# Addressing and prefetch of the next layer's low-rank (lora) weight tiles on the sync queue at the layer boundary

A Trainium2 kernel in raw Bass, reviewed for correctness before it was run.

## The reference

~~~python
import math
import jax, jax.numpy as jnp
from jax import lax
import numpy as np
D_MODEL = 1024
BATCH = 1
SEQ = 512
DEPTH = 2
DEC_BATCH = 8
DEC_SEQ = 4
PAST_LEN = 4096
PAGE_SIZE = 128
BR_W = D_MODEL // 2
N_BRANCH = 3
A_HD = 64
A_HEADS = BR_W // A_HD
LORA_W = 64
LORA_A = 64
LORA_G = 128
A_COLS = 3 * BR_W + LORA_W + LORA_A + LORA_G
B_HD = 128
B_HEADS = BR_W // B_HD
C_HD = 128
C_HEADS = BR_W // C_HD
B_COLS = 4 * BR_W
C_COLS = 4 * BR_W
GATE_COLS = N_BRANCH * D_MODEL
IN_COLS = A_COLS + B_COLS + C_COLS + GATE_COLS
D_FF = ((8 * D_MODEL // 3 + 255) // 256) * 256
CHUNK = 64
RMS_EPS = 1e-6
RWKV_GN_EPS = 64e-5
GN_EPS = 1e-5
F_FLOOR = 1e-30
ROPE_BASE = 10000.0
kernel_name = "hybrid_rwkv7_retnet_hgrn2_step"
def _rmsnorm(x, g):
    xf = x.astype(jnp.float32)
    y = xf * lax.rsqrt(jnp.mean(xf * xf, axis=-1, keepdims=True) + RMS_EPS)
    return (y * g.astype(jnp.float32)).astype(x.dtype)
def _heads(x, n_heads):
    return x.reshape(x.shape[:-1] + (n_heads, x.shape[-1] // n_heads))
def _head_groupnorm(o, eps):
    mu = jnp.mean(o, axis=-1, keepdims=True)
    var = jnp.mean(jnp.square(o - mu), axis=-1, keepdims=True)
    return (o - mu) * lax.rsqrt(var + eps)
def _head_rmsnorm(o, eps):
    return o * lax.rsqrt(jnp.mean(o * o, axis=-1, keepdims=True) + eps)
def _rope(x, pos):
    half = x.shape[-1] // 2
    inv = ROPE_BASE ** (-jnp.arange(half, dtype=jnp.float32) / half)
    ang = pos.astype(jnp.float32)[:, None] * inv[None, :]
    cos = jnp.cos(ang)[None, :, None, :]
    sin = jnp.sin(ang)[None, :, None, :]
    x1, x2 = x[..., :half], x[..., half:]
    return jnp.concatenate([x1 * cos - x2 * sin, x1 * sin + x2 * cos], axis=-1)
def _rwkv7(u, u_prev, s0, mu, w0, w2, a0, a2, g2, k_k, k_a, r_k, ln_w, ln_b):
    f32 = jnp.float32
    B, T, _ = u.shape
    u = u.astype(f32)
    shifted = jnp.concatenate([u_prev.astype(f32)[:, None], u[:, :-1]], axis=1)
    xm = u + mu * (shifted - u)
    cuts = [BR_W, 2 * BR_W, 3 * BR_W, 3 * BR_W + LORA_W, 3 * BR_W + LORA_W + LORA_A]
    r, k, v, wl, al, gl = jnp.split(xm, cuts, axis=-1)
    log_w = -jax.nn.softplus(-(w0 + jnp.tanh(wl) @ w2)) - 0.5
    decay = jnp.exp(-jnp.exp(log_w))
    a = jax.nn.sigmoid(a0 + al @ a2)
    g = jax.nn.sigmoid(gl) @ g2
    kk = _heads(k * k_k, A_HEADS)
    kk = kk / jnp.maximum(jnp.sqrt(jnp.sum(kk * kk, axis=-1, keepdims=True)), 1e-12)
    k = k * (1.0 + (a - 1.0) * k_a)
    r_h, k_h, v_h = _heads(r, A_HEADS), _heads(k, A_HEADS), _heads(v, A_HEADS)
    w_h, a_h = _heads(decay, A_HEADS), _heads(a, A_HEADS)
    def step(S, inp):
        r_t, k_t, v_t, w_t, kk_t, a_t = inp
        sa = jnp.einsum('bhvk,bhk->bhv', S, -kk_t)
        S = (S * w_t[:, :, None, :] + sa[..., :, None] * (kk_t * a_t)[..., None, :]
             + v_t[..., :, None] * k_t[..., None, :])
        return S, jnp.einsum('bhvk,bhk->bhv', S, r_t)
    xs = tuple(jnp.moveaxis(t, 1, 0) for t in (r_h, k_h, v_h, w_h, kk, a_h))
    s_end, o = lax.scan(step, s0.astype(f32), xs)
    o = jnp.moveaxis(o, 0, 1)
    o = _head_groupnorm(o, RWKV_GN_EPS) * _heads(ln_w, A_HEADS) + _heads(ln_b, A_HEADS)
    o = o + jnp.sum(r_h * k_h * _heads(r_k, A_HEADS), axis=-1, keepdims=True) * v_h
    return o.reshape(B, T, BR_W) * g, u[:, -1], s_end
def _retention(q, k, v, s0, log_gamma):
    B, T, H, N = q.shape
    C = math.gcd(T, CHUNK)
    n = T // C
    chunks = lambda t: t.reshape(B, n, C, H, t.shape[-1]).transpose(1, 0, 3, 2, 4)
    idx = jnp.arange(C, dtype=jnp.float32)
    diff = idx[:, None] - idx[None, :]
    lg = log_gamma[:, None, None]
    causal = (diff >= 0).astype(jnp.float32)
    intra = jnp.exp(lg * jnp.maximum(diff, 0.0)) * causal
    q_dec = jnp.exp(log_gamma[:, None] * (idx + 1.0))
    k_dec = jnp.exp(log_gamma[:, None] * (C - 1.0 - idx))
    s_dec = jnp.exp(log_gamma * C)
    def step(S, inp):
        qc, kc, vc = inp
        scores = jnp.einsum('bhtd,bhsd->bhts', qc, kc) * intra
        o = (jnp.einsum('bhts,bhsv->bhtv', scores, vc)
             + jnp.einsum('bhtd,bhdv->bhtv', qc * q_dec[..., None], S))
        S = S * s_dec[:, None, None] + jnp.einsum('bhsd,bhsv->bhdv', kc * k_dec[..., None], vc)
        return S, o
    S, o = lax.scan(step, s0, (chunks(q), chunks(k), chunks(v)))
    return o.transpose(1, 0, 3, 2, 4).reshape(B, T, H, N), S
def _hgrn2(q, lf, k, v, s0):
    B, T, H, N = q.shape
    C = math.gcd(T, CHUNK)
    n = T // C
    chunks = lambda t: t.reshape(B, n, C, H, N).transpose(1, 0, 3, 2, 4)
    mask = jnp.tril(jnp.ones((C, C), dtype=jnp.float32))[None, None, :, :, None]
    def step(S, inp):
        qc, lfc, kc, vc = inp
        b = jnp.cumsum(lfc, axis=2)
        rel = jnp.minimum(b[:, :, :, None, :] - b[:, :, None, :, :], 0.0)
        scores = jnp.einsum('bhtd,bhsd,bhtsd->bhts', qc, kc, jnp.exp(rel) * mask)
        o = (jnp.einsum('bhts,bhsv->bhtv', scores, vc)
             + jnp.einsum('bhtd,bhdv->bhtv', qc * jnp.exp(b), S))
        b_last = b[:, :, -1:, :]
        S = (S * jnp.exp(b_last)[:, :, 0, :, None]
             + jnp.einsum('bhsd,bhsv->bhdv', kc * jnp.exp(b_last - b), vc))
        return S, o
    S, o = lax.scan(step, s0, (chunks(q), chunks(lf), chunks(k), chunks(v)))
    return o.transpose(1, 0, 3, 2, 4).reshape(B, T, H, N), S
def _layer(x, pos, shift, wkv, ret, hg, lb, log_gamma, P):
    f32 = jnp.float32
    B, T, _ = x.shape
    h = _rmsnorm(x, P['norm_mix'])
    u = h @ P['w_in']
    u_a, u_b, u_c, u_g = jnp.split(u, [A_COLS, A_COLS + B_COLS, A_COLS + B_COLS + C_COLS], axis=-1)
    o_a, shift_new, wkv_new = _rwkv7(u_a, shift, wkv, P['rwkv_mu'], P['rwkv_w0'], P['rwkv_w2'],
                                     P['rwkv_a0'], P['rwkv_a2'], P['rwkv_g2'], P['rwkv_kk'],
                                     P['rwkv_ka'], P['rwkv_rk'], P['rwkv_ln_w'], P['rwkv_ln_b'])
    qb, kb, vb, gb = jnp.split(u_b.astype(f32), 4, axis=-1)
    qb = _rope(_heads(qb, B_HEADS), pos)
    kb = _rope(_heads(kb, B_HEADS), pos) * (B_HD ** -0.5)
    ob, ret_new = _retention(qb, kb, _heads(vb, B_HEADS), ret.astype(f32), log_gamma)
    ob = _head_groupnorm(ob, GN_EPS).reshape(B, T, BR_W) * P['ret_gn'] * jax.nn.silu(gb)
    qc, fc, ic, gc = jnp.split(u_c.astype(f32), 4, axis=-1)
    sig_f = jax.nn.sigmoid(fc)
    f_gate = lb + (1.0 - lb) * sig_f
    lf = jnp.log(jnp.maximum(f_gate, F_FLOOR))
    kc = (1.0 - lb) * (1.0 - sig_f)
    oc, hg_new = _hgrn2(_heads(qc, C_HEADS), _heads(lf, C_HEADS), _heads(kc, C_HEADS),
                        _heads(ic, C_HEADS), hg.astype(f32))
    oc = _head_rmsnorm(oc, GN_EPS).reshape(B, T, BR_W) * P['hgrn_gn'] * jax.nn.silu(gc)
    o = jnp.stack([o_a, ob, oc], axis=2).astype(x.dtype)
    p = jnp.einsum('btcw,cwd->btcd', o, P['w_branch'])
    gates = jax.nn.sigmoid(u_g.reshape(B, T, N_BRANCH, D_MODEL))
    m = jnp.sum(gates * p, axis=2)
    x = x + (m @ P['w_out']).astype(x.dtype)
    h2 = _rmsnorm(x, P['norm_ffn'])
    gt, up = jnp.split(h2 @ P['w_ffn_in'], 2, axis=-1)
    x = x + ((jax.nn.silu(gt) * up) @ P['w_ffn_out']).astype(x.dtype)
    dt = x.dtype
    return x, shift_new.astype(dt), wkv_new.astype(dt), ret_new.astype(dt), hg_new.astype(dt)
def setup_inputs(seed: int = 0) -> dict:
    key = jax.random.key(seed)
    ks = iter(jax.random.split(key, 32))
    nrm = lambda shape, s: jax.random.normal(next(ks), shape, jnp.float32) * s
    return {
        "x_prompt": nrm((BATCH, SEQ, D_MODEL), 1.0),
        "x_sample": nrm((DEC_BATCH, DEC_SEQ, D_MODEL), 1.0),
        "state_rwkv_shift": nrm((DEPTH, DEC_BATCH, A_COLS), 1.0),
        "state_rwkv_wkv": nrm((DEPTH, DEC_BATCH, A_HEADS, A_HD, A_HD), 0.3),
        "state_ret": nrm((DEPTH, DEC_BATCH, B_HEADS, B_HD, B_HD), 0.3),
        "state_hgrn": nrm((DEPTH, DEC_BATCH, C_HEADS, C_HD, C_HD), 0.3),
        "norm_mix": 1.0 + nrm((DEPTH, D_MODEL), 0.02),
        "w_in": nrm((DEPTH, D_MODEL, IN_COLS), D_MODEL ** -0.5),
        "rwkv_mu": jax.random.uniform(next(ks), (DEPTH, A_COLS), jnp.float32),
        "rwkv_w0": jax.random.uniform(next(ks), (DEPTH, BR_W), jnp.float32, -6.0, -1.0),
        "rwkv_w2": nrm((DEPTH, LORA_W, BR_W), 0.5 * LORA_W ** -0.5),
        "rwkv_a0": nrm((DEPTH, BR_W), 0.1),
        "rwkv_a2": nrm((DEPTH, LORA_A, BR_W), LORA_A ** -0.5),
        "rwkv_g2": nrm((DEPTH, LORA_G, BR_W), LORA_G ** -0.5),
        "rwkv_kk": 0.85 + nrm((DEPTH, BR_W), 0.02),
        "rwkv_ka": 1.0 + nrm((DEPTH, BR_W), 0.02),
        "rwkv_rk": nrm((DEPTH, BR_W), 0.1),
        "rwkv_ln_w": 1.0 + nrm((DEPTH, BR_W), 0.02),
        "rwkv_ln_b": nrm((DEPTH, BR_W), 0.02),
        "ret_gn": 1.0 + nrm((DEPTH, BR_W), 0.02),
        "hgrn_lb": nrm((DEPTH, BR_W), 1.0),
        "hgrn_gn": 1.0 + nrm((DEPTH, BR_W), 0.02),
        "w_branch": nrm((DEPTH, N_BRANCH, BR_W, D_MODEL), BR_W ** -0.5),
        "w_out": nrm((DEPTH, D_MODEL, D_MODEL), D_MODEL ** -0.5),
        "norm_ffn": 1.0 + nrm((DEPTH, D_MODEL), 0.02),
        "w_ffn_in": nrm((DEPTH, D_MODEL, 2 * D_FF), D_MODEL ** -0.5),
        "w_ffn_out": nrm((DEPTH, D_FF, D_MODEL), D_FF ** -0.5),
        "norm_final": 1.0 + nrm((D_MODEL,), 0.02),
    }
def reference(x_prompt, x_sample, state_rwkv_shift, state_rwkv_wkv, state_ret, state_hgrn,
              norm_mix, w_in, rwkv_mu, rwkv_w0, rwkv_w2, rwkv_a0, rwkv_a2, rwkv_g2, rwkv_kk,
              rwkv_ka, rwkv_rk, rwkv_ln_w, rwkv_ln_b, ret_gn, hgrn_lb, hgrn_gn, w_branch, w_out,
              norm_ffn, w_ffn_in, w_ffn_out, norm_final):
    f32 = jnp.float32
    sm = jax.nn.softmax(hgrn_lb.astype(f32), axis=0)
    lower = jnp.cumsum(sm, axis=0) - sm[0:1]
    log_gamma = jnp.log(1.0 - 2.0 ** (-5.0 - jnp.arange(B_HEADS, dtype=f32)))
    pos_p = jnp.arange(x_prompt.shape[1], dtype=jnp.int32)
    pos_s = PAST_LEN + jnp.arange(x_sample.shape[1], dtype=jnp.int32)
    bp = x_prompt.shape[0]
    dt = x_prompt.dtype
    z_shift = jnp.zeros((bp, A_COLS), dt)
    z_wkv = jnp.zeros((bp, A_HEADS, A_HD, A_HD), dt)
    z_ret = jnp.zeros((bp, B_HEADS, B_HD, B_HD), dt)
    z_hg = jnp.zeros((bp, C_HEADS, C_HD, C_HD), dt)
    xp, xs = x_prompt, x_sample
    sp, wp, rp, hp, ss, ws, rs, hs = [], [], [], [], [], [], [], []
    for l in range(DEPTH):
        P = {
            'norm_mix': norm_mix[l], 'w_in': w_in[l], 'rwkv_mu': rwkv_mu[l],
            'rwkv_w0': rwkv_w0[l], 'rwkv_w2': rwkv_w2[l], 'rwkv_a0': rwkv_a0[l],
            'rwkv_a2': rwkv_a2[l], 'rwkv_g2': rwkv_g2[l], 'rwkv_kk': rwkv_kk[l],
            'rwkv_ka': rwkv_ka[l], 'rwkv_rk': rwkv_rk[l], 'rwkv_ln_w': rwkv_ln_w[l],
            'rwkv_ln_b': rwkv_ln_b[l], 'ret_gn': ret_gn[l], 'hgrn_gn': hgrn_gn[l],
            'w_branch': w_branch[l], 'w_out': w_out[l], 'norm_ffn': norm_ffn[l],
            'w_ffn_in': w_ffn_in[l], 'w_ffn_out': w_ffn_out[l],
        }
        xp, a1, a2, a3, a4 = _layer(xp, pos_p, z_shift, z_wkv, z_ret, z_hg, lower[l], log_gamma, P)
        xs, b1, b2, b3, b4 = _layer(xs, pos_s, state_rwkv_shift[l], state_rwkv_wkv[l],
                                    state_ret[l], state_hgrn[l], lower[l], log_gamma, P)
        sp.append(a1); wp.append(a2); rp.append(a3); hp.append(a4)
        ss.append(b1); ws.append(b2); rs.append(b3); hs.append(b4)
    y_prompt = _rmsnorm(xp, norm_final)
    y_sample = _rmsnorm(xs, norm_final)
    return (y_prompt, y_sample, jnp.stack(sp), jnp.stack(wp), jnp.stack(rp), jnp.stack(hp),
            jnp.stack(ss), jnp.stack(ws), jnp.stack(rs), jnp.stack(hs))
_drawn_inputs = setup_inputs
def setup_inputs(seed=0):
    import zlib
    import numpy as np
    out = dict(_drawn_inputs(seed))
    spreads = {}
    factors = {'rwkv_ln_w': 6.6,
     'rwkv_ln_b': 6.302,
     'ret_gn': 5.977,
     'hgrn_gn': 5.64,
     'norm_ffn': 2.704,
     'norm_final': 3.098}
    for name, (base, spread) in spreads.items():
        noise = np.random.default_rng([zlib.crc32(name.encode()), seed]).standard_normal(out[name].shape)
        drawn = base * np.exp(spread * noise) if base else spread * noise
        out[name] = __import__('jax').numpy.asarray(drawn.astype(out[name].dtype))
    for name, factor in factors.items():
        out[name] = (out[name] * factor).astype(out[name].dtype)
    return out
~~~

## The kernel before

This version gave wrong values:

~~~text
output 0 (1, 512, 1024): relative error 2.084e-01 (under 2e-2 is asked for); farthest at (0, 1, 314): 0.3587256073951721 for 4.029197692871094
output 1 (8, 4, 1024): relative error 1.900e-01 (under 2e-2 is asked for); farthest at (6, 1, 555): 1.693235158920288 for -1.3047007322311401
output 2 (2, 1, 1792): relative error 3.622e-01 (under 2e-2 is asked for); farthest at (1, 0, 1673): 2.370267629623413 for -2.4400627613067627
output 3 (2, 1, 8, 64, 64): relative error 3.428e-01 (under 2e-2 is asked for); farthest at (1, 0, 1, 8, 28): 2.8221468925476074 for -2.7755236625671387
output 4 (2, 1, 4, 128, 128): relative error 8.814e-06 (under 2e-2 is asked for); farthest at (0, 0, 3, 2, 27): -1.388676404953003 for -1.388759970664978
output 5 (2, 1, 4, 128, 128): relative error 4.728e-06 (under 2e-2 is asked for); farthest at (1, 0, 0, 45, 122): 0.7421746253967285 for 0.7421528100967407
output 6 (2, 8, 1792): relative error 3.740e-01 (under 2e-2 is asked for); farthest at (1, 1, 1747): -3.2484638690948486 for 1.7530648708343506
output 7 (2, 8, 8, 64, 64): relative error 2.909e-01 (under 2e-2 is asked for); farthest at (1, 3, 6, 57, 43): -8.033720970153809 for -3.669448137283325
output 8 (2, 8, 4, 128, 128): relative error 2.092e-05 (under 2e-2 is asked for); farthest at (1, 1, 0, 66, 18): 0.020766746252775192 for 0.021064922213554382
output 9 (2, 8, 4, 128, 128): relative error 1.327e-05 (under 2e-2 is asked for); farthest at (1, 4, 2, 58, 125): 0.7162487506866455 for 0.7163481116294861
~~~

Parts that the change does not touch are left out, as marked.

~~~python
from contextlib import ExitStack
import concourse.bass as bass
from concourse import mybir
import math
import numpy as np
F32 = mybir.dt.float32
F32R = mybir.dt.float32r
ACT = mybir.ActivationFunctionType
ALU = mybir.AluOpType
P = 128
D = 1024
KD = D // P
SEQ, DEC_B, DEC_T = 512, 8, 4
DEC = DEC_B * DEC_T
TOK = SEQ + DEC
HT = TOK // 2
DEPTH, STAGES = 2, 4
HD = 64
NC = TOK // HD + 1
TOKP = NC * HD
C = 128
BR_W = 512
FF_T = 22
GROUPS, PER = 3, 3
UPW = 1 + SEQ + DEC_B * (1 + DEC_T)
RING = 4
DECAY = math.exp(-0.5)
LN_SCALE = 2.0 ** 20
(MU_R, MU_K, MU_V, W0, A0, KK, KA, RK, LN_W, LN_B, RET_GN, HG_GN, LB0, LB1) = range(14)
N_PAR = 14
KA1, LOW, OML = 14, 15, 16
X_READY = 2 * KD + 1
LEVELS = [1, 2, 4, 8, 16, 32, 64]
# ... lines 34 to 51 left out
GR = range(GROUPS)
SMALL_A = ([f"{n}{g}" for g in GR for n in ("score", "tok")] + [f"L{g}" for g in GR] + ["B_vt"]
# ... lines 54 to 56 left out
B_AND_C = ["B_sc", "B_kt", "A_var", "C_sc0", "B_kv", "C_sc1", "B_dkv", "C_sc2", "C_sc3", "C_sc4", "B_mean", "C_sc5",
           "B_var", "C_sc6", "C_sc7", "C_kt", "C_kv", "C_dkv", "C_var"]
Q_JOBS = ["zw", "za", "zg", "ss"] + SMALL_A + B_AND_C
P_HEAD = [("B0", 1), ("B1", 0), ("G0", 1), ("B2", 0), ("B3", 1), ("C0", 0), ("C1", 1), ("C2", 0), ("A_out", 1), ("C3", 0)]
NEXT = ["N0", "N1", "N2"]
PROJ = ["B0", "B1", "G0", "B2", "B3"]
FILL = {"stage": ["C0", "C1", "C2", "C3", "G1", "N0", "G2", "N1", "G3", "N2", "G4"],
        "last": ["C0", "C1", "C2", "C3", "G1", "G2", "G3", "G4", "G5", "G6", "G7", "G8"]}
P_TAIL = {"stage": [("G1", 0), ("N0", 1), ("G2", 0), ("B_out", 1), ("N1", 1), ("G3", 0), ("N2", 1), ("G4", 0), ("C_out", 1)],
          "last": [("G1", 0), ("G2", 1), ("G3", 0), ("B_out", 1), ("G4", 1), ("G5", 0), ("G6", 1), ("G7", 0), ("C_out", 1), ("G8", 1)]}
GATES = {"stage": 5, "last": 9}
N_GATES = 3 * KD
# ... lines 69 to 73 left out
MERGE = [f"b{u}{c}" for u in range(2) for c in range(3)]
PSUM_TURNS = Turns([
    ("norm1", 1, [("sum", "Q0")]),
    ("lora", 1, [("t0", "P0"), ("t1", "P1")]),
    ("first", 1, [("N0", "P0"), ("N1", "P1"), ("N2", "Q1")]),
    ("stage", STAGES - 1, stage_jobs("stage")),
# ... lines 80 to 86 left out
LATER_SLOTS = [
# ... lines 88 to 92 left out
RING_TURNS = Turns([
    ("lora", 1, [("t0", 0), ("t1", 1)]),
    ("first", 1, [("N0", 2), ("N1", 3), ("N2", 0)]),
    ("stage", STAGES - 1, [(n, (i + 1) % RING) for i, n in enumerate(tiles_of("stage"))]),
# ... lines 97 to 99 left out
USED_TURNS = Turns(LATER_SLOTS)
FIRST_FOUR = (("lora", "t0"), ("lora", "t1"), ("first", "N0"), ("first", "N1"))
# ... lines 102 to 104 left out
SPLIT_HERE = ("lora", "first", "stage", "last")
SPLIT_TURNS = Turns([
    ("lora", 1, in_halves(["t0", "t1"], 0)),
    ("first", 1, in_halves(NEXT, 2)),
    ("stage", STAGES - 1, in_halves(tiles_of("stage"), 5)),
# ... lines 110 to 115 left out
ROWS = {"H1": 0, "O": KD, "M": KD + 12, "H2": 2 * KD + 12, "FF": 3 * KD + 12}
ROWS_N = 3 * KD + 12 + 2 * FF_T
PRODUCTS = """par shift_diff shout xm0 xm1 xm2 pads xv_pads kkr sq floor ln rn kk kt k2 beta bsum dc dca ea er ek pc
# ... lines 119 to 122 left out
def trunk(nc, A, OUT, XD):
    with ExitStack() as ctx:
        def sb(name, *shape):
            return ctx.enter_context(nc.sbuf_tensor(name, [P, *shape], F32))
# ... lines 127 to 132 left out
        def sb_split(name, *shape):
            with nc.sbuf_tensor(name, [P, *shape], F32R) as v:
                return v
        def sem(name):
            return ctx.enter_context(nc.semaphore(name))
        HL1 = sb_split("HL1", KD, TOK)
        X = sb("X", KD, TOK)
        HH = sb_split("HH", KD, TOK)
        H = sb("H", KD, TOK)
        WR = sb_split("WR", RING, 1024)
        W = sb("W", RING, 1024)
        WS = ctx.enter_context(nc.sbuf_tensor("WS", [P, 4, 512], F32R))
        K = {n: sb("c_" + n, *s) for n, s in CONST_SHAPES.items()}
        PAR = sb("PAR", DEPTH * STAGES, N_PAR)
        PARC = sb("PARC", DEPTH * STAGES, 3)
        LPAR = sb("LPAR", DEPTH + 1, 2 * KD + 2)
        SHIN = sb("SHIN", DEPTH * STAGES, 3, DEC_B)
        SHINL = sb("SHINL", DEPTH, 2, DEC_B)
        SHOUT = sb("SHOUT", DEPTH * STAGES, 3, 1 + DEC_B)
        SHOUTL = sb("SHOUTL", DEPTH, 2, 1 + DEC_B)
        GF = sb("GF", KD)
        SMX = sb("SMX", 6, STAGES)
        PJ = sb("PJ", 17)
        LP = sb("LP", 2 * KD + 2)
        RCJ = sb("RCJ", RC_W)
        LWJ = sb("LWJ", 3, P)
        TW = sb("TW", TOK)
        TG = sb("TG", TOK)
        UBR = sb_split("UBR", 3 * TOK + 640)
        UB = sb("UB", 3 * TOK + 640)
        UC = sb("UC", 3 * TOK + 640)
        SD = sb("SD", DEC_B * HD)
        GB = sb("GB", TOK)
        GD = nc.dram_tensor("gates_waiting", (N_GATES, P, TOK), F32, kind="Internal").ap()
        WORKN, ON = 18400, 3 * STAGES * TOK
        BIGR = sb_split("BIGR", ON + WORKN)
        BIG = sb("BIG", ON + WORKN)
        O = BIG[:, 0:ON].rearrange("p (a b) -> p a b", b=TOK)
        WORK = BIG[:, ON:]
        at = [0]
        def carve(*shape):
            n = int(np.prod(shape))
            v = WORK[:, at[0]:at[0] + n]
            at[0] += n
            assert at[0] <= WORKN, at[0]
            if len(shape) == 2:
                return v.rearrange("p (a b) -> p a b", b=shape[1])
            if len(shape) == 3:
                return v.rearrange("p (a b c) -> p a b c", b=shape[1], c=shape[2])
            return v
        UPF = WORK[:, WORKN - 3 * UPW:]
        UP = UPF.rearrange("p (a b) -> p a b", b=UPW)
        UPLF = BIG[:, 15000:15000 + 2 * UPW]
        UPL = UPLF.rearrange("p (a b) -> p a b", b=UPW)
        DFF = carve(3 * UPW)
        DF = DFF.rearrange("p (a b) -> p a b", b=UPW)
        at[0] = 0
        NR = carve(NC, 2 * HD)
        AK = carve(NC, 2 * HD)
        LF = carve(NC, HD)
        at[0] = 6 * UPW
        XM = carve(3, TOKP)
        T = [carve(TOK) for _ in range(6)]
        AR_AT = at[0]
        AR = carve(NC, 2, HD)
        BT = carve(NC, HD)
        KT = carve(NC, HD)
        TK = carve(4, NC, HD)
        N16 = carve(NC, HD)
        L16 = carve(NC, HD)
        NL2 = carve(NC, 2, HD)
        NL4 = carve(NC, 2, HD)
        TT = [carve(NC, HD) for _ in range(2)]
        U = carve(NC, HD)
        ST = [carve(HD) for _ in range(2)]
        SOUT = carve(HD)
        XTB = carve(HD)
        PC = carve(16)
        LO32, LO64 = BT, KT
        L8 = WORK[:, 6 * UPW + 3 * TOKP:6 * UPW + 3 * TOKP + NC * HD].rearrange("p (a b) -> p a b", b=HD)
        WQ = [N16, L16]
        ZD = NL2
        UMV = WORK[:, 6 * UPW + 3 * TOKP + 3 * TOK:6 * UPW + 3 * TOKP + 3 * TOK + 1024]
        UM, VM = UMV[:, 0:512], UMV[:, 512:1024]
        SDO_A = WORK[:, 6 * UPW + 3 * TOKP + NC * HD:6 * UPW + 3 * TOKP + NC * HD + 512]
        BQ, BK = UB[:, 0:TOK], UB[:, TOK:2 * TOK]
        at[0] = 0
        QD = carve(TOK)
        QP, KS, FG = carve(TOK), carve(TOK), carve(TOK)
        TMP = [carve(TOK), FG]
        TOT = {1: carve(TOK)}
        assert at[0] <= 6 * UPW
        at[0] = 6 * UPW
        SDN, SDO = ({n: carve(DEC_B * P) for n in "BC"} for _ in range(2))
        assert at[0] <= AR_AT
        at[0] = AR_AT
        ATT, KTK, SS, VMB, OSB, OSQ = ({n: carve(w) for n in "BC"} for w in (TOK, 5 * P, 4 * P, DEC_B * P, TOK, TOK))
        SS = {n: v.rearrange("p (a b) -> p a b", b=P) for n, v in SS.items()}
        TOT.update({h: carve(TOK // h if h <= 4 else SEQ // h) for h in LEVELS[1:] + [128]})
        assert at[0] <= WORKN - 3 * UPW
        FF = BIG[:, KD * TOK:(KD + FF_T) * TOK].rearrange("p (a b) -> p a b", b=TOK)
        H2H = blocks(BIGR[:, 0:KD * TOK], TOK)
        AG = [GB, UB[:, 3 * TOK:4 * TOK]]
        MP = [UC[:, i * TOK:(i + 1) * TOK] for i in range(3)]
        at_r = [0]
        def carve_split(n):
            at_r[0] += n
            return BIGR[:, at_r[0] - n:at_r[0]]
        OL, OH = (blocks(carve_split(ON), TOK) for _ in range(2))
        M = blocks(BIG[:, 2 * ON:2 * ON + KD * TOK], TOK)
        ML = blocks(carve_split(KD * TOK), TOK)
        FH, FL = blocks(BIGR[:, (KD + FF_T) * TOK:(KD + FF_T + 2) * TOK], TOK), blocks(UBR[:, TOK:3 * TOK], TOK)
        SG = blocks(BIG[:, at_r[0]:at_r[0] + len(MERGE) * TOK], TOK)
        HL = blocks(carve_split(KD * TOK), TOK)
        SW = [None, (carve_split(1024), carve_split(1024)), tuple(blocks_of(WS, 2 * q) for q in range(2))]
        SW[0] = carve_split(512), carve_split(512)
        SW.append((WS[:, 1], WS[:, 3]))
        TH, TL = H2H, HL
        RSTD = UB[:, 0:TOK]
        NT = [UB[:, i * TOK:(i + 1) * TOK] for i in (1, 2)]
        SQ = [UC[:, i * TOK:(i + 1) * TOK] for i in range(2)]
        SUM = UC[:, 2 * TOK:3 * TOK]
        ps = {n: ctx.enter_context(nc.psum_tensor("ps" + n, [P, 2, 512], F32)) for n in ("P0", "P1", "Q0", "Q1")}
        full = {n: sem(n + "_full") for n in ps}
        emptied = {n: sem(n + "_emptied") for n in ps}
        landed = [sem(f"w{s}_landed") for s in range(RING)]
        used = [sem(f"w{s}_used") for s in range(RING)]
        high_part = [sem(f"w_high{s}") for s in range(4)]
        split = [sem(f"w_split{s}") for s in range(4)]
        split_used = [sem(f"w_split_used{s}") for s in range(4)]
        rows_high, rows_split = sem("rows_high"), sem("rows_split")
        plain_high, plain_split, lr_scaled = sem("plain_rows_high"), sem("plain_rows_split"), sem("lora_scaled")
        par_loaded = sem("par_loaded")
        S = {n: sem(n) for n in PRODUCTS}
        go, dve_go, pool_go = sem("pe_waits_passed"), sem("dve_waits_passed"), sem("pool_waits_passed")
        sp_go = sem("sp_waits_passed")
        act_done, dve_done = sem("act_section_done"), sem("dve_section_done")
        x_stored, x_back = [sem(f"x{h}_in_dram") for h in range(2)], sem("x_back_from_dram")
        first_loaded, loaded, large_loaded = (sem(n) for n in ("first_inputs_loaded", "small_constants", "large_constants"))
        N_FIRST, N_LARGE = 5, len(LARGE) + 2
        N_SMALL = len(CONST_ORDER) - 2 - len(LARGE)
        lwj_in, sd_in = sem("lwj_in"), {n: sem("states_in_" + n) for n in "ABC"}
        up_written = sem("next_rows_written")
        prep, lbs, lp_ready = sem("prep"), sem("lb_steps"), sem("layer_params")
        sum_clear = sem("sum_of_squares_clear")
        sq_done, sq_used, rstd_ready, h_ready = (sem(n) for n in ("norm_square", "norm_square_used", "norm_rstd", "h_tile"))
        lr_up, lr_diff, lr_mix, lr_act = (sem(n) for n in ("lora_up", "lora_diff", "lora_mix", "lora_act"))
        m_pr, m_add = sem("gated"), sem("merged")
        gate_stored = sem("gate_in_dram")
        gate_in, gate_ready = [sem(f"gate{s}_back") for s in range(len(MERGE))], sem("gate_ready")
        x_ready, f_sig, f_gated = sem("x_updated"), sem("f_sigmoid"), sem("f_gated")
        out_sems = {n: sem("st_" + n) for n in OUT}
        block = ctx.enter_context(nc.Block())
        def wait_full(e, l, ph, i, use):
            n = PSUM_TURNS.place(ph, use)
            e.wait_ge(full[n], PSUM_TURNS.earlier(l, ph, i, use) + 1)
            return ps[n]
        def wait_emptied(e, l, ph, i, use):
            e.wait_ge(emptied[PSUM_TURNS.place(ph, use)], PSUM_TURNS.earlier(l, ph, i, use) + 2)
        def wait_free(e, l, ph, i, use):
            n = PSUM_TURNS.place(ph, use)
            e.wait_ge(emptied[n], PSUM_TURNS.earlier(l, ph, i, use) + 1)
            return ps[n]
        def fullof(ph, use):
            return full[PSUM_TURNS.place(ph, use)]
        def emptyof(ph, use):
            return emptied[PSUM_TURNS.place(ph, use)]
        def halves(v):
            return v.rearrange("p (a b) -> p a b", b=HT)
        def pair(b):
            return b[:, :, 0:HT]
        @block.sync
        def _(sp):
            sp.dma_start(PAR[:], A["par"]).then_inc(par_loaded, 16)
            for dst, n in ((X, "x"), (K["mean128"], "mean128"), (K["eps"], "eps"), (LPAR[:, 0:DEPTH], "lpar"), (SHINL, "shinl")):
                sp.dma_start(dst[:], A[n]).then_inc(first_loaded, 16)
            sp.wait_ge(first_loaded, 16 * N_FIRST)
            def load(l, ph, i, use, src, n=1024):
                s = RING_TURNS.place(ph, use)
                if ph in SPLIT_HERE and (ph, use) not in FIRST_FOUR:
                    half = use + "b"
                    sp.wait_ge(split_used[SPLIT_TURNS.place(ph, half)], SPLIT_TURNS.earlier(l, ph, i, half))
                elif ph in SPLIT_HERE:
                    sp.wait_ge(used[s], l * USED_TURNS.total[s] + 1)
                else:
                    sp.wait_ge(used[s], USED_TURNS.earlier(l, ph, i, use) + 1)
                sp.dma_start(W[:, s, 0:n], src.rearrange("a p n -> p (a n)")).then_inc(landed[s], 16)
            for t in range(2):
                load(0, "lora", 0, f"t{t}", A["w_lora"][t:t + 1])
            for n in CONST_ORDER:
                if n not in LARGE + ["mean128", "eps"]:
                    sp.dma_start(K[n][:], A[n]).then_inc(loaded, 16)
            sp.sem_inc(sp_go, 1)
            with sp.Fori(0, DEPTH) as l:
                for p, use in enumerate(NEXT[:2]):
                    load(l, "first", 0, use, A["w_stage"][bass.ds(l * STAGES * 11 + p, 1)])
                for h in range(2):
                    sp.wait_ge(x_ready, X_READY + l * 2 * KD - 4 + 4 * h)
                    sp.sem_inc(sp_go, 1)
                    sp.dma_start(XD[:, 4 * h:4 * h + 4], X[:, 4 * h:4 * h + 4]).then_inc(x_stored[h], 16)
                load(l, "first", 0, NEXT[2], A["w_stage"][bass.ds(l * STAGES * 11 + 2, 1)])
                def load_lwj(n):
                    sp.dma_start(LWJ[:], A["lw"][bass.ds(n, 1)].rearrange("a p n -> p (a n)")).then_inc(lwj_in, 16)
                sp.wait_ge(act_done, l * 8 + 1)
                load_lwj(l * STAGES)
                sp.sem_inc(sp_go, 1)
                def stage(j, last):
                    ph, turn = ("last", 0) if last else ("stage", j)
                    it = sp.snap(l * STAGES + j)
                    places = {f"{n}{t}": it * 11 + 3 + 4 * k + t for k, n in enumerate("BC") for t in range(4)}
                    places |= {use: it * 11 + 11 + p for p, use in enumerate(NEXT)}
                    for p, use in enumerate(tiles_of(ph)):
                        if p == 9 and not last:
                            wait_emptied(sp, l, ph, turn, "zg")
                            load_lwj(it + 1)
                        if use[0] == "G":
                            load(l, ph, turn, use, A["w_gate"][bass.ds(l * N_GATES + j * GATES["stage"] + int(use[1:]), 1)])
                        else:
                            load(l, ph, turn, use, A["w_stage"][bass.ds(places[use], 1)])
                with sp.Fori(0, STAGES - 1) as j:
                    stage(j, False)
                sp.sem_inc(sp_go, 1)
                stage(STAGES - 1, True)
                for s, use in enumerate(MERGE):
                    if s < 3:
                        tile = tiles_of("last")[s - 3] + "b"
                        sp.wait_ge(split_used[SPLIT_TURNS.place("last", tile)], SPLIT_TURNS.earlier(l, "last", 0, tile) + 2)
                        sp.sem_inc(sp_go, 1)
                    load(l, "merge", 0, use, A["w_br"][bass.ds(l * N_GATES + s, 1)], 512)
                    if s == 3:
                        sp.wait_ge(act_done, l * 8 + 9)
                        sp.wait_ge(dve_done, l * 8 + 9)
                        sp.sem_inc(sp_go, 1)
                    for g in range(3 * s - 9, 3 * s - 6) if 3 <= s < 5 else ():
                        sp.wait_ge(gate_stored, (l * N_GATES + g) * 16 + 32)
                        sp.dma_start(SG[:, g], GD[g]).then_inc(gate_in[g], 16)
                sp.sem_inc(sp_go, 1)
                with sp.Fori(1, KD // 2) as i:
                    for s, use in enumerate(MERGE):
                        load(l, "merge", i, use, A["w_br"][bass.ds(l * N_GATES + i * 6 + s, 1)], 512)
                with sp.Fori(0, KD // 2) as i:
                    for t in range(2):
                        load(l, "out", i, f"t{t}", A["w_out"][bass.ds(l * 8 + i * 2 + t, 1)])
                with sp.Fori(0, FF_T // 2) as i:
                    for t in range(2):
                        load(l, "ffn1", i, f"g{t}", A["w_f1"][bass.ds(l * 44 + i * 4 + 2 * t, 1)])
                        load(l, "ffn1", i, f"u{t}", A["w_f1"][bass.ds(l * 44 + i * 4 + 2 * t + 1, 1)])
                def second_matrix(i):
                    for t in range(2):
                        load(l, "ffn2", i, f"t{t}", A["w_f2"][bass.ds(l * 2 * FF_T + i * 2 + t, 1)], 512)
                with sp.Fori(0, FF_T - 3) as i:
                    second_matrix(i)
                for t in range(2):
                    load(l + 1, "lora", 0, f"t{t}", A["w_lora"][bass.ds(t, 1)])
                sp.sem_inc(sp_go, 1)
                with sp.Fori(FF_T - 3, FF_T) as i:
                    second_matrix(i)
            sp.wait_ge(h_ready, (DEPTH + 1) * KD)
            sp.dma_start(OUT["y"], H[:]).then_inc(out_sems["y"], 16)
            sp.wait_ge(S["shout"], DEPTH * STAGES)
            sp.dma_start(OUT["sh"], SHOUT[:]).then_inc(out_sems["sh"], 16)
            sp.wait_ge(lr_up, DEPTH)
            sp.dma_start(OUT["shl"], SHOUTL[:]).then_inc(out_sems["shl"], 16)
            sp.wait_ge(out_sems["y"], 16)
            sp.wait_ge(out_sems["sh"], 16)
            sp.wait_ge(out_sems["shl"], 16)
        @block.gpsimd
        def _(pool):
            pool.wait_ge(first_loaded, 16 * N_FIRST)
            for n in LARGE:
                pool.dma_start(K[n][:], A[n]).then_inc(large_loaded, 16)
            pool.dma_start(SHIN[:], A["shin"]).then_inc(large_loaded, 16)
            pool.dma_start(GF[:], A["gf"]).then_inc(large_loaded, 16)
            def split_columns(l, ph, i, use, src, high, low, name=None):
                name = name or use
                q, turn = SPLIT_TURNS.place(ph, name), SPLIT_TURNS.earlier(l, ph, i, name)
                pool.wait_ge(landed[RING_TURNS.place(ph, use)], (RING_TURNS.earlier(l, ph, i, use) + 1) * 16)
                pool.wait_ge(split_used[q], turn + 1)
                pool.sem_inc(pool_go, 1)
                pool.tensor_scalar(high, src, 1.0, 0.0, ALU.mult, ALU.add).then_inc(high_part[q], 1)
                pool.wait_ge(high_part[q], turn + 1)
                pool.tensor_tensor(low, src, high, ALU.subtract).then_inc(split[q], 1)
                pool.wait_ge(split[q], turn + 1)
            def split_half(l, ph, i, use, half):
                s, name = RING_TURNS.place(ph, use), use + "ab"[half]
                here = slice(512 * half, 512 * half + 512)
                split_columns(l, ph, i, use, W[:, s, here], WS[:, SPLIT_TURNS.place(ph, name)], WR[:, s, here], name)
            def split_halves(l, ph, i, uses):
                for use in uses:
                    for half in range(2):
                        split_half(l, ph, i, use, half)
            def rank_halves(n):
                for half in range(2):
                    for use in ("t0", "t1"):
                        if half == 1 and use == "t0":
                            pool.wait_ge(split_used[3], SPLIT_TURNS.earlier(n, "lora", 0, "t1b") + 1)
                        split_half(n, "lora", 0, use, half)
            rank_halves(0)
            pool.sem_inc(pool_go, 1)
            with pool.Fori(0, DEPTH) as l:
                for half in range(2):
                    for use in NEXT[:2]:
                        split_half(l, "first", 0, use, half)
                split_halves(l, "first", 0, NEXT[2:])
                pool.wait_ge(loaded, 16 * N_SMALL)
                pool.wait_ge(large_loaded, 16 * N_LARGE)
                pool.sem_inc(pool_go, 1)
                def stage(j, last):
                    ph, turn = ("last", 0) if last else ("stage", j)
                    it = pool.snap(l * STAGES + j)
                    def sample_values(n, v):
                        wait_emptied(pool, l, ph, turn, f"{n}_vt")
                        pool.tensor_tensor(blocks(VMB[n][0:DEC], P), bc(v[0:DEC, SEQ:SEQ + P], 1, DEC_B),
                                           bc(K["maskd"][0:DEC], 2, P), ALU.mult).then_inc(S[f"{n}_vm"], 1)
                    def add_level(n):
                        wait_emptied(pool, l, ph, turn, f"C_sc{n}")
                        pool.wait_ge(S["C_add"], it * 8 + n)
                        att, tmp = ATT["C"], TMP[n % 2]
                        if n < 3:
                            pool.tensor_tensor(att[0:DEC, SEQ:TOK], att[0:DEC, SEQ:TOK], tmp[0:DEC, SEQ:TOK], ALU.add)
                        pool.tensor_tensor(att[:, 0:SEQ], att[:, 0:SEQ], tmp[:, 0:SEQ], ALU.add).then_inc(S["C_add"], 1)
                    def split_fill(a, b):
                        for n in range(a, b):
                            split_half(l, ph, turn, FILL[ph][n // 2], n % 2)
                    split_halves(l, ph, turn, PROJ[:1])
                    pool.wait_ge(dve_done, it * 2 + 1)
                    pool.sem_inc(pool_go, 1)
                    pool.dma_start(SD[:], A["s_wkv"][bass.ds(it, 1)].rearrange("a p n -> p (a n)")).then_inc(sd_in["A"], 16)
                    split_halves(l, ph, turn, PROJ[1:])
                    split_fill(0, 12)
                    wait_full(pool, l, ph, turn, "A_out")
                    sample_values("B", UB[:, 3 * TOK:])
                    pool.wait_ge(S["B_q"], it + 1)
                    pool.tensor_tensor(blocks(QD[:, 0:SEQ], C), blocks(BQ[:, 0:SEQ], C), bc(RCJ[:, RC_QD:RC_QD + C], 1, 4), ALU.mult)
                    pool.tensor_tensor(blocks(QD[:, SEQ:TOK], 4), blocks(BQ[:, SEQ:TOK], 4),
                                       bc(RCJ[:, RC_QD + C:RC_QD + C + 4], 1, DEC_B), ALU.mult).then_inc(S["B_qd"], 1)
                    split_fill(12, 14)
                    pool.wait_ge(dve_done, it * 2 + 2)
                    pool.wait_ge(act_done, it * 2 + 2)
                    pool.sem_inc(pool_go, 1)
                    pool.dma_start(SDN["B"], A["s_ret"][bass.ds(it, 1)].rearrange("a p n -> p (a n)")).then_inc(sd_in["B"], 16)
                    pool.dma_start(SDN["C"], A["s_hg"][bass.ds(it, 1)].rearrange("a p n -> p (a n)")).then_inc(sd_in["C"], 16)
                    split_fill(14, 15)
                    add_level(1)
                    split_fill(15, 16)
                    sample_values("C", UC[:, 3 * TOK:])
                    add_level(2)
                    split_fill(16, 17)
                    add_level(3)
                    split_fill(17, 18)
                    add_level(4)
                    split_fill(18, 20)
                    add_level(5)
                    split_fill(20, 21)
                    add_level(6)
                    split_fill(21, 22)
                    add_level(7)
                    split_fill(22, 2 * len(FILL[ph]))
                with pool.Fori(0, STAGES - 1) as j:
                    stage(j, False)
                pool.sem_inc(pool_go, 1)
                stage(STAGES - 1, True)
                def split_weights(ph, i, use, n=1024):
                    s = RING_TURNS.place(ph, use)
                    high, low = (v[:, 0:n] for v in SW[SPLIT_TURNS.place(ph, use)])
                    split_columns(l, ph, i, use, W[:, s, 0:n], high, low)
                    pool.sem_inc(used[s], 1)
                split_weights("merge", 0, "b00", 512)
                pool.wait_ge(act_done, l * 8 + 9)
                pool.wait_ge(dve_done, l * 8 + 9)
                pool.sem_inc(pool_go, 1)
                split_weights("merge", 0, "b01", 512)
                pool.wait_ge(split_used[3], SPLIT_TURNS.earlier(l, "ffn2", 0, "t1") + 1)
                for use in MERGE[2:]:
                    split_weights("merge", 0, use, 512)
                pool.sem_inc(pool_go, 1)
                with pool.Fori(1, KD // 2) as i:
                    for use in MERGE:
                        split_weights("merge", i, use, 512)
                with pool.Fori(0, KD // 2) as i:
                    for t in range(2):
                        split_weights("out", i, f"t{t}")
                with pool.Fori(0, FF_T // 2) as i:
                    for t in range(2):
                        split_weights("ffn1", i, f"g{t}")
                        split_weights("ffn1", i, f"u{t}")
                split_weights("ffn2", 0, "t0", 512)
                pool.wait_ge(split_used[2], (l + 1) * SPLIT_TURNS.total[2] + 1)
                split_weights("ffn2", 0, "t1", 512)
                pool.sem_inc(pool_go, 1)
                with pool.Fori(1, FF_T) as i:
                    for t in range(2):
                        split_weights("ffn2", i, f"t{t}", 512)
                rank_halves(l + 1)
        @block.tensor
        def _(pe):
            pe.wait_ge(first_loaded, 16 * N_FIRST)
            unreleased = []
            def release():
                if unreleased:
                    l_, ph, i, use, weights = unreleased.pop()
                    wait_full(pe, l_, ph, i, use)
                    pe.sem_inc(weights, 1)
            def three_products(out, w, high, low, first, last):
                for n, (a_, x_) in enumerate(((w[0], high), (w[0], low), (w[1], high))):
                    for a in range(2):
                        mm = pe.matmul(out[:, a, 0:HT], a_, x_[:, a * HT:(a + 1) * HT],
                                       start=(first and n == 0), stop=(last and n == 2))
                return mm
            def weights_split(l, ph, i, use):
                q = SPLIT_TURNS.place(ph, use)
                pe.wait_ge(split[q], SPLIT_TURNS.earlier(l, ph, i, use) + 1)
                return q
            def project_split(l, ph, i, use, high, low, kn=KD, rows=None):
# ... lines 547 to 589 left out
            with pe.Fori(0, DEPTH) as l:
                for half in range(2):
                    if half:
                        norm(l, "norm1", 2 * l)
                    for t in range(2):
                        for k in range(4 * half, 4 * half + 4):
                            if t == 0:
                                pe.wait_ge(plain_split, l * KD + k + 1)
                            project_step(l, "lora", 0, f"t{t}", k, TH, TL)
                pe.sem_inc(go, 1)
                pe.wait_ge(loaded, 16 * N_SMALL)
# ... lines 601 to 608 left out
                def stage(j, last):
                    ph, turn = ("last", 0) if last else ("stage", j)
                    it = pe.snap(l * STAGES + j)
                    it1 = pe.snap(it + 1)
                    project(l, ph, turn, "B0")
                    pe.wait_ge(lr_act, l * 2 + 2)
# ... lines 615 to 950 left out
        def _(act):
# ... lines 952 to 995 left out
            with act.Fori(0, DEPTH) as l:
                norm(l, "norm1")
                for t in range(2):
                    act.wait_ge(dve_done, l * 8 + 1)
                    spread(l, "lora", 0, t, f"t{t}", UPL)
                high_h(l)
                act.wait_ge(loaded, 16 * N_SMALL)
# ... lines 1003 to 1010 left out
                def stage(j, last):
                    ph, turn = ("last", 0) if last else ("stage", j)
                    it = act.snap(l * STAGES + j)
                    it1 = act.snap(it + 1)
                    def taken(use, dst, src, **kw):
                        act.activation(dst, src, kw.pop("func", ACT.Copy), **kw).then_inc(emptyof(ph, use), 1)
# ... lines 1017 to 1023 left out
                    def evacuate(n, t):
                        U_ = UB if n == "B" else UC
# ... lines 1026 to 1031 left out
                    def values(n):
                        U_ = UB if n == "B" else UC
# ... lines 1034 to 1246 left out
        def _(dve):
# ... lines 1248 to 1324 left out
            with dve.Fori(0, DEPTH) as l:
                norm(l, LP[:, 0:KD], ROWS["H1"], HL1, l * 16 + 16)
                wait_emptied(dve, l, "lora", 0, "t0")
                wait_emptied(dve, l, "lora", 0, "t1")
                for t in range(2):
                    tt(UPL[:, t, 1:1 + SEQ], UPL[:, t, 1:1 + SEQ], RSTD[:, 0:SEQ], ALU.mult).then_inc(lr_scaled, 1)
# ... lines 1331 to 1343 left out
                def stage(j, last):
                    ph, turn = ("last", 0) if last else ("stage", j)
                    it = dve.snap(l * STAGES + j)
                    it1 = dve.snap(it + 1)
                    w = lambda s: dve.wait_ge(s, it1)
                    par = lambda n: PJ[:, n:n + 1]
# ... lines 1350 to 1461 left out
                    bonus()
                    for use, bank, src, other in (("I2", 1, 0, "nl4"), ("I3", 1, 1, "l8"), ("I4", 1, 0, None),
                                                  ("M2", 0, 1, None), ("M4", 0, 0, None)):
                        if use == "I4":
# ... lines 1466 to 1468 left out
                        for g in GR:
                            c = PER * g
                            b = filled(f"{use}{g}")
                            if other:
                                dve.wait_ge(S[other], it * GROUPS + (g + 1))
                            m = PER if use == "I2" else prompt_chunks(g)
                            emptied_by(f"{use}{g}", tt(TT[1 - src][:, c:c + m], TT[src][:, c:c + m],
# ... lines 1476 to 1695 left out
RC_M, RC_MD, RC_QD, RC_KD, RC_G, RC_W = 0, 128, 160, 292, 294, 296
CONST_SHAPES = {
# ... lines 1698 to 1702 left out
CONST_ORDER = list(CONST_SHAPES)
LARGE = ["cos", "sin", "reset", "hm", "rc"]
# ... lines 1705 to 1709 left out
def constants():
    f = np.float32
    i, t = np.arange(P), np.arange(TOK)
    k = {"eye128": np.eye(P, dtype=f), "eye64": np.tile(np.eye(HD, dtype=f), (2, 1))}
    same = (i[:, None] // HD == i[None] // HD).astype(f)
    k["heads1"], k["headsmean"], k["mean128"] = same, same / HD, np.full((P, P), 1 / P, f)
    k["eps"] = np.tile(np.array([1e-6, 64e-5, 1e-5], f), (P, 1))
# ... lines 1717 to 1722 left out
    k["reset"] = np.tile((~start).astype(f), (P, 1))
    s, u = i[:HD, None], i[None, :HD]
    blk = (s // DEC_T == u // DEC_T)
    two = lambda m: np.tile(m.astype(f), (2, 1))
# ... lines 1727 to 1754 left out
def layout(x):
# ... lines 1756 to 1761 left out
    def tile(w, start, n=P):
        return w[:, :, :, start:start + n].reshape(w.shape[0], P, -1)
    lora = 3 * BR_W
    a["w_lora"] = np.stack([tile(wi, lora), tile(wi, lora + P)], 1).reshape(DEPTH * 2, P, 1024)
    ra, rb, rc_ = 0, a_cols, a_cols + 2048
    st = []
# ... lines 1768 to 1793 left out
    chan = lambda v: v.reshape(v.shape[0], -1, P).transpose(2, 0, 1)
    a["lpar"] = np.concatenate([chan(x["norm_mix"]), chan(x["norm_ffn"]), chan(mu[:, lora:lora + 256])], 2)
    a["gf"] = x["norm_final"].reshape(KD, P).T
    sh = x["state_rwkv_shift"]
    a["shin"] = (sh[:, :, :lora].reshape(DEPTH, DEC_B, 3, STAGES, P).transpose(4, 0, 3, 2, 1)
                 .reshape(P, DEPTH * STAGES, 3, DEC_B))
    a["shinl"] = sh[:, :, lora:].reshape(DEPTH, DEC_B, 2, P).transpose(3, 0, 2, 1)
    s = x["state_rwkv_wkv"].reshape(DEPTH, DEC_B, STAGES, 2, HD, HD)
    a["s_wkv"] = s.transpose(0, 2, 3, 5, 1, 4).reshape(DEPTH * STAGES, P, DEC_B * HD)
# ... lines 1803 to 1805 left out
OUT_SHAPES = {"y": (P, KD, TOK), "sh": (P, DEPTH * STAGES, 3, 1 + DEC_B), "shl": (P, DEPTH, 2, 1 + DEC_B),
# ... lines 1807 to 1809 left out
def kernel(**inputs):
# ... lines 1811 to 1814 left out
    a = {n: nc.dram_tensor("in_" + n, v.shape, mybir.dt.from_np(v.dtype), kind="ExternalInput").ap() for n, v in arrays.items()}
    out = {n: nc.dram_tensor("out_" + n, s, F32, kind="ExternalOutput").ap() for n, s in OUT_SHAPES.items()}
    x_dram = nc.dram_tensor("x_waiting", (P, KD, TOK), F32, kind="Internal").ap()
# ... lines 1818 to 1833 left out
~~~

## The change

The kernel streams its weight tiles through a four-slot ring (only the small `lw` matrices go to `LWJ` instead), and the low-rank tiles `t0` and `t1` of a layer are to be in slots 0 and 1 when that layer starts. The earlier request at the end of each layer addressed `w_lora` by `t` alone, so layer 1 was given layer 0's tiles. The change computes the index of the other layer's pair once per trip, `other = sp.snap(2 * DEPTH - 2 - l * 2)`, and takes the layer-independent request out of the tail of the second FFN matrix's stream.

~~~diff
--- before.py
+++ after.py
@@ -323,8 +323,9 @@
                 if n not in LARGE + ["mean128", "eps"]:
                     sp.dma_start(K[n][:], A[n]).then_inc(loaded, 16)
             sp.sem_inc(sp_go, 1)
             with sp.Fori(0, DEPTH) as l:
+                other = sp.snap(2 * DEPTH - 2 - l * 2)
                 for p, use in enumerate(NEXT[:2]):
                     load(l, "first", 0, use, A["w_stage"][bass.ds(l * STAGES * 11 + p, 1)])
                 for h in range(2):
                     sp.wait_ge(x_ready, X_READY + l * 2 * KD - 4 + 4 * h)
@@ -381,10 +382,8 @@
                     for t in range(2):
                         load(l, "ffn2", i, f"t{t}", A["w_f2"][bass.ds(l * 2 * FF_T + i * 2 + t, 1)], 512)
                 with sp.Fori(0, FF_T - 3) as i:
                     second_matrix(i)
-                for t in range(2):
-                    load(l + 1, "lora", 0, f"t{t}", A["w_lora"][bass.ds(t, 1)])
                 sp.sem_inc(sp_go, 1)
                 with sp.Fori(FF_T - 3, FF_T) as i:
                     second_matrix(i)
             sp.wait_ge(h_ready, (DEPTH + 1) * KD)
~~~

## The check

The check is the build for the chip, then a run in the instruction-level simulator with its race detector on. The run must end, and the outputs must be finite and agree with the reference within bounds. The ways it can end:

A. it passes
B. a data race: two accesses to the same memory (SBUF, PSUM or DRAM) that nothing orders, a PSUM bank conflict among them
C. a semaphore race: a wait that different increments can meet, or an increment or clear that is not ordered with a wait and can change what the wait sees
D. deadlock or hang: instructions wait on each other for ever, whether the build finds the cycle, the simulator stops, or the run times out
E. NaN or inf turns up in an output or on the way
F. wrong values: finite, but they differ from the reference by more than the check allows
G. a read of memory that was never written or still holds another tile's data, or an access out of bounds
H. the build refuses the kernel: no space, an operand or instruction that the hardware rules do not allow, or a check of the builder such as low-precision accumulation
I. the chip stops the program with an error

## The review, before the run

**What the edit does to the instruction streams.** Only the sync queue changes. It gains a snapped value `other`, which is 2 for l=0 and 0 for l=1. It loses both `load(l + 1, "lora", 0, f"t{t}", ...)` requests. The whole sync block is visible, and nothing in it reads `other`. The hunk sizes (8 to 9 lines, 10 to 8 lines) leave no room for a replacement request. The only remaining lora loads are the two before the loop, `load(0, "lora", 0, f"t{t}", A["w_lora"][t:t + 1])`.

**Diagnosis behind the edit (sound).** `w_lora` has DEPTH * 2 = 4 entries. The old `bass.ds(t, 1)` gave layer 1 entries 0 and 1 instead of 2 and 3. That fits the old errors: layer 1's shift and wkv outputs are wrong, while the ret and hgrn states agree to about 1e-5.

**Ring semaphores, slots 0 and 1 (least trust).** Let R be the number of slot-0 loads that `RING_TURNS` counts per layer, including one for lora `t0`.
- Layer 0: one load before the loop and R-1 inside it, so `landed[0]` ends at 16·R.
- At the end of the layer the gpsimd queue still runs `rank_halves(l + 1)`. Its first `split_columns` waits for `landed[0] >= (RING_TURNS.earlier(1, "lora", 0, "t0") + 1) * 16`, which is 16·(R+1).
- The counter is short by exactly one DMA. The Trainium skill's page "DMA: Bandwidth & Descriptors" says a completed DMA adds 16, so a missing DMA cannot be made up by partial increments.
- `landed[1]` is short for `t1` in the same way.

**Could a later load fill the count?** After its last `second_matrix`, sync enters l=1.
- It loads `N0` and `N1` into slots 2 and 3. These wait on `used[2]` and `used[3]`, which the ffn2 splits satisfy, but they do not touch `landed[0]` or `landed[1]`.
- It then passes the `x_ready` waits and stores X.
- The next slot-0 load is `N2`, which is not in `FIRST_FOUR`. It waits for `split_used[place("N2b")] >= SPLIT_TURNS.earlier(1, "first", 0, "N2b")`.
- Gpsimd's own first use waits for turn + 1 = 1, so `split_used` must start with one credit. The `N2` wait therefore lets only the most recent earlier use of that split slot be outstanding.
- The helper `in_halves` is left out. If it hands out the four split slots in turn, a lora half and an `N0` half precede `N2b` in that slot. The lora half of layer 1 must then have been released by PE.
- PE cannot release it, because gpsimd has not split it; gpsimd is at the first half, waiting for `landed[0]`.

**The cycle.** Gpsimd waits for `landed[0]`, sync (at `N2`) waits for a `split_used` that PE gives, and PE waits for `split[...]` of layer 1's `t0`, which gpsimd gives. ACT and DVE then starve behind PE. This is the unsatisfiable set of semaphore waits that the skill's "Debugging Trainium Hangs" page names.

Even if layer 1 got through, the same short count returns at `rank_halves(2)`. No sync load follows there at all, so gpsimd would never finish.

**Checked and found safe.**
- The ffn2 loads in the last three trips keep their own `used[s]` waits. The removed waits guarded only the removed loads.
- W slots 0 and 1 are not overwritten early, because the `N2` load is blocked.
- Layer 0 reads nothing unwritten; its lora tiles are loaded before the loop.
- PSUM turns, accumulation flags, SBUF carving and dtypes are untouched. The earlier version ran to the end with finite values and no race reported.
- `other` is an affine expression of the loop variable like the other snaps; its negative coefficient is a small build risk.

If the `N2` wait were looser than computed, `N2`'s data would satisfy `landed[0]` and be taken for `t0`. That would give `t0` the wrong values, but gpsimd would still hang, since `landed[1]` is short for `t1` in the same way.

Chances: A 1%, B 2%, C 2%, D 90%, E 0.5%, F 2%, G 0.5%, H 1.5%, I 0.5%.

Forecast: D.

## The result

The version deadlocked.

~~~text
DeadlockException: Deadlock detected!
simulate(): machine quiescent with 20 timeline(s) still parked — deadlock:
  core 0 I-12680: parked on SemWait { wait: SyncWait { sync_type: semaphore, id: 102, ant_name: Some("Q0_full"), wait_mode: sem_ge_reg, wait_value: None, wait_reg: Some("Activation_tmp_12677") }, receive_overhead_ns: 8 }
  core 0 I-12682: parked on DeviceAcquire { device: Engine { engine: Activation, component: WAIT_STAGE }, role: OTHER, parts: DeviceParts { mask: 65535, mode: 0 } }
  core 0 I-14271: parked on SemWait { wait: SyncWait { sync_type: semaphore, id: 228, ant_name: Some("norm_rstd"), wait_mode: sem_ge_reg, wait_value: None, wait_reg: Some("DVE_tmp_14268") }, receive_overhead_ns: 7 }
  core 0 I-14272: parked on DeviceAcquire { device: Engine { engine: DVE, component: WAIT_STAGE }, role: OTHER, parts: DeviceParts { mask: 65535, mode: 0 } }
  core 0 I-16297: parked on SemWait { wait: SyncWait { sync_type: semaphore, id: 125, ant_name: Some("w_split_used1"), wait_mode: sem_ge_reg, wait_value: None, wait_reg: Some("SP_tmp_120") }, receive_overhead_ns: 0 }
  core 0 I-16452: parked on SemWait { wait: SyncWait { sync_type: semaphore, id: 108, ant_name: Some("w0_landed"), wait_mode: sem_ge_reg, wait_value: None, wait_reg: Some("Pool_tmp_2289") }, receive_overhead_ns: 8 }
  core 0 I-16584: parked on DeviceAcquire { device: Engine { engine: DVE, component: WAIT_STAGE }, role: OTHER, parts: DeviceParts { mask: 65535, mode: 0 } }
  core 0 I-2363: parked on DeviceAcquire { device: Engine { engine: PE, component: WAIT_STAGE }, role: OTHER, parts: DeviceParts { mask: 65535, mode: 0 } }
  core 0 I-2363: parked on SemWait { wait: SyncWait { sync_type: semaphore, id: 120, ant_name: Some("w_split0"), wait_mode: sem_ge_reg, wait_value: None, wait_reg: Some("PE_tmp_2360") }, receive_overhead_ns: 29 }
  core 0 I-2364: parked on DeviceAcquire { device: Engine { engine: PE, component: WAIT_STAGE }, role: OTHER, parts: DeviceParts { mask: 65535, mode: 0 } }
  core 0 I-2365: parked on DeviceAcquire { device: Engine { engine: PE, component: WAIT_STAGE }, role: OTHER, parts: DeviceParts { mask: 65535, mode: 0 } }
  core 0 I-2366: parked on DeviceAcquire { device: Engine { engine: PE, component: WAIT_STAGE }, role: OTHER, parts: DeviceParts { mask: 65535, mode: 0 } }
  core 0 I-2367: parked on DeviceAcquire { device: Engine { engine: PE, component: WAIT_STAGE }, role: OTHER, parts: DeviceParts { mask: 65535, mode: 0 } }
  core 0 I-2368: parked on DeviceAcquire { device: Engine { engine: PE, component: WAIT_STAGE }, role: OTHER, parts: DeviceParts { mask: 65535, mode: 0 } }
[cut]
~~~

## The repair

A later version passed the same check. Against the failing version:

~~~diff
--- before.py
+++ after.py
@@ -318,19 +318,19 @@
                     sp.wait_ge(used[s], USED_TURNS.earlier(l, ph, i, use) + 1)
                 sp.dma_start(W[:, s, 0:n], src.rearrange("a p n -> p (a n)")).then_inc(landed[s], 16)
             for t in range(2):
                 load(0, "lora", 0, f"t{t}", A["w_lora"][t:t + 1])
             for n in CONST_ORDER:
                 if n not in LARGE + ["mean128", "eps"]:
                     sp.dma_start(K[n][:], A[n]).then_inc(loaded, 16)
             sp.sem_inc(sp_go, 1)
             with sp.Fori(0, DEPTH) as l:
-                other = sp.snap(2 * DEPTH - 2 - l * 2)
+                other = sp.snap(DEPTH - 1 - l)
                 for p, use in enumerate(NEXT[:2]):
                     load(l, "first", 0, use, A["w_stage"][bass.ds(l * STAGES * 11 + p, 1)])
                 for h in range(2):
                     sp.wait_ge(x_ready, X_READY + l * 2 * KD - 4 + 4 * h)
                     sp.sem_inc(sp_go, 1)
                     sp.dma_start(XD[:, 4 * h:4 * h + 4], X[:, 4 * h:4 * h + 4]).then_inc(x_stored[h], 16)
                 load(l, "first", 0, NEXT[2], A["w_stage"][bass.ds(l * STAGES * 11 + 2, 1)])
                 def load_lwj(n):
                     sp.dma_start(LWJ[:], A["lw"][bass.ds(n, 1)].rearrange("a p n -> p (a n)")).then_inc(lwj_in, 16)
@@ -377,18 +377,20 @@
                 with sp.Fori(0, FF_T // 2) as i:
                     for t in range(2):
                         load(l, "ffn1", i, f"g{t}", A["w_f1"][bass.ds(l * 44 + i * 4 + 2 * t, 1)])
                         load(l, "ffn1", i, f"u{t}", A["w_f1"][bass.ds(l * 44 + i * 4 + 2 * t + 1, 1)])
                 def second_matrix(i):
                     for t in range(2):
                         load(l, "ffn2", i, f"t{t}", A["w_f2"][bass.ds(l * 2 * FF_T + i * 2 + t, 1)], 512)
                 with sp.Fori(0, FF_T - 3) as i:
                     second_matrix(i)
+                for t in range(2):
+                    load(l + 1, "lora", 0, f"t{t}", A["w_lora"][bass.ds(other * 2 + t, 1)])
                 sp.sem_inc(sp_go, 1)
                 with sp.Fori(FF_T - 3, FF_T) as i:
                     second_matrix(i)
             sp.wait_ge(h_ready, (DEPTH + 1) * KD)
             sp.dma_start(OUT["y"], H[:]).then_inc(out_sems["y"], 16)
             sp.wait_ge(S["shout"], DEPTH * STAGES)
             sp.dma_start(OUT["sh"], SHOUT[:]).then_inc(out_sems["sh"], 16)
             sp.wait_ge(lr_up, DEPTH)
             sp.dma_start(OUT["shl"], SHOUTL[:]).then_inc(out_sems["shl"], 16)
~~~

## Which parts matter

Each of these was run through the same check:

- only the part of the repair at lines 327 to 327 (from `other = sp.snap(2 * DEPTH - 2 - l * 2)`) of the failing version: deadlocked, as before
- only the part of the repair at lines 386 to 386 (from `sp.sem_inc(sp_go, 1)`) of the failing version: was refused by the build ("IndexError: For AP AP { tensor: Py(0x7f72411540e0), offset: Int(0), ap: BoxedI64Pairs([[131072, 4], [1024, 128], [1, 1024]]), const_val: None, runtime_checks: RuntimeChecks(None), dep_tracking_offset: None }, index DynSlice(start=RuntimeValue(val=BinaryOp(left=RuntimeValue(val=BinaryOp(left=RuntimeValue(val=2, min_val=2, max_val=2, guaranteed_mod_val=0, out_of_modulus=2), right=RuntimeValue(val=BinaryOp(left=RuntimeValue(val=RegisterHandles(handles=(RegisterHandle(name="SP_SP___fori_77_i_snap_80", engine=SP),)), min_val=0, max_val=1, guaranteed_mod_val=0")

## Why

**The fault.** The edit removed the only request that brings low-rank tiles for a later layer:

`load(l + 1, "lora", 0, f"t{t}", A["w_lora"][bass.ds(t, 1)])`

What it added, `other = sp.snap(2 * DEPTH - 2 - l * 2)`, is read by nothing. The consumers were left as they were. Gpsimd still ends each layer with `rank_halves(l + 1)`, and PE still begins each layer with `project_step(l, "lora", 0, ...)`.

**The count.** Every ring load adds 16 to `landed[s]`. A split waits for `(RING_TURNS.earlier(l, ph, i, use) + 1) * 16`, and the ring table still counts lora `t0` and `t1` once per layer. The two loads before the loop serve layer 0. For layer 1, slots 0 and 1 are each one DMA short.

**The order of events.** The tool prints no layer, so the trips follow from the code. The waits of layer 0 are those of the earlier version, which ran to its end.

1. Gpsimd, at the end of layer 0, enters `rank_halves(1)`. Its first split, of `t0`, waits on `landed[0]`: parked on `w0_landed`. The load it needs stood earlier in sync's order, before the last three `second_matrix` trips, and no longer exists.
2. Sync finishes layer 0, issues `N0` and `N1` of layer 1, passes the `x_ready` waits and comes to `N2`. That load waits on a `split_used`: parked on `w_split_used1`. If the halves take the four split slots in turn, the wait needs the release of a low-rank half, which gpsimd must split and PE must use first. `N2` is also the next load into ring slot 0, so nothing later can make up `landed[0]`.
3. PE, at the start of layer 1, waits for the first half of `t0`: parked on `w_split0`, which gpsimd raises.
4. ACT is parked on `Q0_full`. `norm1` has its sum in Q0, and in the layer loop PE calls `norm(l, "norm1", 2 * l)` only when `half` is 1, after the steps it is stuck on. DVE is parked on `norm_rstd`, further down the same chain.

**The repair.** The restored two lines are the cure:

`load(l + 1, "lora", 0, f"t{t}", A["w_lora"][bass.ds(other * 2 + t, 1)])`

They bring the missing 16 on each slot. They also mend the older wrong values, since layer 1 now gets entries 2 and 3 instead of 0 and 1. The request made at l=1 fetches entries 0 and 1 again. It feeds `rank_halves(2)`, whose waits run whether or not a layer follows.

The change to `sp.snap(DEPTH - 1 - l)` alone deadlocked as before, so it plays no part in the hang. It fits `other` to the factor in the index. With the old `other` (2, then 0), the restored load indexes up to 2 * 2 + 1 = 5 in a dimension of 4. The build refused that combination with an IndexError on an access pattern whose first pair is `[131072, 4]`. The printed message is cut before it states the bound. The two edits are therefore needed together in this form.

The old `other` already counts in tiles, so restoring the load with `bass.ds(other + t, 1)` would index 2, 3 and then 0, 1. That smaller repair is not run.

**Not settled.** The wait values sit in registers and are not printed, and `in_halves` is left out. That `w_split_used1` is the slot of `N2b` agrees with the message but is not shown line by line. The ACT and DVE bodies are left out too, so the last links rest on semaphore names.

## On a chip

Yes, it would hang on a chip: the increment that gpsimd waits for is never issued, so no timing could satisfy the wait, and the run would end in an execute timeout. This rests on the code and on the Trainium skill's page "Debugging Trainium Hangs", which lists unsatisfiable semaphore waits as a cause of hangs; no chip run is shown.

## The review in hindsight

The review was right in both letter and mechanism. The deciding step was to look for a reader of the new value and a replacement for the removed request: "nothing in it reads `other`", and "The only remaining lora loads are the two before the loop". It then set that against a consumer the change did not touch, `rank_halves(l + 1)`, and found `landed[0]` "short by exactly one DMA".

It also tested the way out, whether a later load could fill the count. It named `N2` as the next load into slot 0 and argued that its `split_used` wait closes the cycle. The message shows the three waits it named: `w0_landed`, a `split_used`, and `w_split0` on PE. The slot order it had to assume for `N2b`, because `in_halves` is left out, is marked as an assumption there, and `w_split_used1` agrees with it.

One small doubt did not come true. The "negative coefficient" of `other` did not stop the build of the failing version. The build refusal seen later came when the load was restored with an index that doubled an already doubled value.

## What to carry to other kernels

When a change removes or moves a load, find every wait that counts it, on every queue, and compare increments with waits over all loop trips, the extra turn after the last trip included. A new value that nothing reads is a sign that the other half of an edit is missing. When an index expression and its use are edited apart, work out the largest index in the units of the tensor's dimension: here `other * 2 + t` with the doubled `other` reached 5 in a dimension of 4, and the build refused it.
